# First MLA head pair: the two value-tile evacuations are moved from VectorE to ScalarE, and the surrounding VectorE steps are reordered

A Trainium2 kernel in raw Bass, reviewed for correctness before it was run.

## The reference

~~~python
import math
import jax, jax.numpy as jnp
from jax import lax
import numpy as np
D_MODEL = 1024
BATCH = 1
SEQ = 512
DEPTH = 2
CHUNK = 64
Q_BLOCK = 128
N_MIXERS = 2
N_A = (DEPTH + 1) // 2
N_B = DEPTH // 2
MLA_HEADS = 8
MLA_NOPE = 128
MLA_ROPE = 64
MLA_V = 128
MLA_Q_RANK = 384
MLA_KV_RANK = 256
MLA_IN = MLA_Q_RANK + MLA_KV_RANK + MLA_ROPE
ROPE_THETA = 10000.0
DIFF_HEADS = 8
DIFF_HEAD_DIM = 64
DIFF_V = 2 * DIFF_HEAD_DIM
DIFF_IN = 3 * DIFF_HEADS * 2 * DIFF_HEAD_DIM
D_FF = -(-8 * D_MODEL // (3 * 256)) * 256
ALPHA = (2 * DEPTH) ** 0.25
BETA = (8 * DEPTH) ** -0.25
LN_EPS = 1e-5
RMS_EPS = 1e-6
NEG_BIG = -1e30
def _layernorm(x, g, b):
    x32 = x.astype(jnp.float32)
    mu = jnp.mean(x32, axis=-1, keepdims=True)
    var = jnp.mean(jnp.square(x32 - mu), axis=-1, keepdims=True)
    y = (x32 - mu) * lax.rsqrt(var + LN_EPS) * g.astype(jnp.float32) + b.astype(jnp.float32)
    return y.astype(x.dtype)
def _rmsnorm(x, g):
    x32 = x.astype(jnp.float32)
    y = x32 * lax.rsqrt(jnp.mean(jnp.square(x32), axis=-1, keepdims=True) + RMS_EPS)
    return (y * g.astype(jnp.float32)).astype(x.dtype)
def _chunk_mask(q_start, seq):
    q_idx = q_start + jnp.arange(Q_BLOCK)
    k_idx = jnp.arange(seq)
    return (k_idx[None, :] // CHUNK) <= (q_idx[:, None] // CHUNK)
def _rope_tables(seq, dtype):
    inv_freq = ROPE_THETA ** (-jnp.arange(0, MLA_ROPE, 2, dtype=jnp.float32) / MLA_ROPE)
    ang = jnp.arange(seq, dtype=jnp.float32)[:, None] * inv_freq[None, :]
    return jnp.cos(ang).astype(dtype), jnp.sin(ang).astype(dtype)
def _apply_rope(x, cos, sin):
    x1, x2 = jnp.split(x, 2, axis=-1)
    return jnp.concatenate([x1 * cos - x2 * sin, x1 * sin + x2 * cos], axis=-1)
def _to_blocks(t, n_blocks):
    b = t.shape[0]
    t = t.reshape((b, n_blocks, Q_BLOCK) + t.shape[2:])
    return jnp.moveaxis(t, 1, 0)
def _from_blocks(t):
    t = jnp.moveaxis(t, 0, 1)
    return t.reshape((t.shape[0], t.shape[1] * t.shape[2]) + t.shape[3:])
def _mla_mixer(x, w_in, g_q, g_kv, w_uq, w_ukv, w_o):
    b, s, _ = x.shape
    h = x @ w_in
    c_q, c_kv, k_rope = jnp.split(h, [MLA_Q_RANK, MLA_Q_RANK + MLA_KV_RANK], axis=-1)
    c_q = _rmsnorm(c_q, g_q)
    c_kv = _rmsnorm(c_kv, g_kv)
    q = (c_q @ w_uq).reshape(b, s, MLA_HEADS, MLA_NOPE + MLA_ROPE)
    q_nope, q_rope = q[..., :MLA_NOPE], q[..., MLA_NOPE:]
    kv = (c_kv @ w_ukv).reshape(b, s, MLA_HEADS, MLA_NOPE + MLA_V)
    k_nope, v = kv[..., :MLA_NOPE], kv[..., MLA_NOPE:]
    cos, sin = _rope_tables(s, x.dtype)
    q_rope = _apply_rope(q_rope, cos[:, None, :], sin[:, None, :])
    k_rope = _apply_rope(k_rope, cos, sin)
    scale = (MLA_NOPE + MLA_ROPE) ** -0.5
    n_blocks = s // Q_BLOCK
    def block(args):
        i, qn_b, qr_b = args
        logits = (jnp.einsum('bqhd,bkhd->bhqk', qn_b, k_nope, preferred_element_type=jnp.float32)
                  + jnp.einsum('bqhd,bkd->bhqk', qr_b, k_rope, preferred_element_type=jnp.float32))
        logits = jnp.where(_chunk_mask(i * Q_BLOCK, s), logits * scale, NEG_BIG)
        p = jax.nn.softmax(logits, axis=-1)
        o = jnp.einsum('bhqk,bkhd->bqhd', p.astype(v.dtype), v, preferred_element_type=jnp.float32)
        return o.astype(x.dtype)
    o = lax.map(block, (jnp.arange(n_blocks), _to_blocks(q_nope, n_blocks), _to_blocks(q_rope, n_blocks)))
    o = _from_blocks(o).reshape(b, s, MLA_HEADS * MLA_V)
    return o @ w_o
def _diff_mixer(x, w_in, lam_q1, lam_k1, lam_q2, lam_k2, g_sub, w_o, lambda_init):
    b, s, _ = x.shape
    qk_w = DIFF_HEADS * 2 * DIFF_HEAD_DIM
    h = x @ w_in
    q, k, v = jnp.split(h, [qk_w, 2 * qk_w], axis=-1)
    q = q.reshape(b, s, DIFF_HEADS, 2, DIFF_HEAD_DIM)
    k = k.reshape(b, s, DIFF_HEADS, 2, DIFF_HEAD_DIM)
    v = v.reshape(b, s, DIFF_HEADS, DIFF_V)
    f32 = jnp.float32
    lam = (jnp.exp(jnp.sum(lam_q1.astype(f32) * lam_k1.astype(f32)))
           - jnp.exp(jnp.sum(lam_q2.astype(f32) * lam_k2.astype(f32))) + lambda_init)
    slopes = jnp.exp2(-8.0 * jnp.arange(1, DIFF_HEADS + 1, dtype=f32) / DIFF_HEADS)
    scale = DIFF_HEAD_DIM ** -0.5
    n_blocks = s // Q_BLOCK
    k_pos = jnp.arange(s)
    def block(args):
        i, q_b = args
        q_pos = i * Q_BLOCK + jnp.arange(Q_BLOCK)
        dist = jnp.abs(q_pos[:, None] - k_pos[None, :]).astype(f32)
        logits = jnp.einsum('bqhmd,bkhmd->bmhqk', q_b, k, preferred_element_type=f32) * scale
        logits = logits - slopes[:, None, None] * dist
        logits = jnp.where(_chunk_mask(i * Q_BLOCK, s), logits, NEG_BIG)
        p = jax.nn.softmax(logits, axis=-1)
        a = p[:, 0] - lam * p[:, 1]
        o = jnp.einsum('bhqk,bkhe->bqhe', a.astype(v.dtype), v, preferred_element_type=f32)
        return o.astype(x.dtype)
    o = lax.map(block, (jnp.arange(n_blocks), _to_blocks(q, n_blocks)))
    o = _from_blocks(o)
    o = _rmsnorm(o, g_sub) * (1.0 - lambda_init)
    return o.reshape(b, s, DIFF_HEADS * DIFF_V) @ w_o
def _swiglu(x, w_gu, w_down):
    gate, up = jnp.split(x @ w_gu, 2, axis=-1)
    return (jax.nn.silu(gate) * up) @ w_down
def first_inputs(seed: int = 0) -> dict:
    key = jax.random.key(seed)
    ks = jax.random.split(key, 24)
    n = jax.random.normal
    f = jnp.float32
    d = D_MODEL
    return {
        "x": n(ks[0], (BATCH, SEQ, d), f),
        "mla_w_in": n(ks[1], (N_A, d, MLA_IN), f) * d ** -0.5,
        "mla_g_q": 1.0 + 0.02 * n(ks[2], (N_A, MLA_Q_RANK), f),
        "mla_g_kv": 1.0 + 0.02 * n(ks[3], (N_A, MLA_KV_RANK), f),
        "mla_w_uq": n(ks[4], (N_A, MLA_Q_RANK, MLA_HEADS * (MLA_NOPE + MLA_ROPE)), f) * MLA_Q_RANK ** -0.5,
        "mla_w_ukv": n(ks[5], (N_A, MLA_KV_RANK, MLA_HEADS * (MLA_NOPE + MLA_V)), f) * MLA_KV_RANK ** -0.5,
        "mla_w_o": n(ks[6], (N_A, MLA_HEADS * MLA_V, d), f) * (MLA_HEADS * MLA_V) ** -0.5 * BETA,
        "diff_w_in": n(ks[7], (N_B, d, DIFF_IN), f) * d ** -0.5,
        "diff_lam_q1": 0.1 * n(ks[8], (N_B, DIFF_HEAD_DIM), f),
        "diff_lam_k1": 0.1 * n(ks[9], (N_B, DIFF_HEAD_DIM), f),
        "diff_lam_q2": 0.1 * n(ks[10], (N_B, DIFF_HEAD_DIM), f),
        "diff_lam_k2": 0.1 * n(ks[11], (N_B, DIFF_HEAD_DIM), f),
        "diff_g_sub": 1.0 + 0.02 * n(ks[12], (N_B, DIFF_V), f),
        "diff_w_o": n(ks[13], (N_B, DIFF_HEADS * DIFF_V, d), f) * (DIFF_HEADS * DIFF_V) ** -0.5 * BETA,
        "ln_mix_g": 1.0 + 0.02 * n(ks[14], (DEPTH, d), f),
        "ln_mix_b": 0.02 * n(ks[15], (DEPTH, d), f),
        "ffn_w_gu": n(ks[16], (DEPTH, d, 2 * D_FF), f) * d ** -0.5,
        "ffn_w_down": n(ks[17], (DEPTH, D_FF, d), f) * D_FF ** -0.5 * BETA,
        "ln_ffn_g": 1.0 + 0.02 * n(ks[18], (DEPTH, d), f),
        "ln_ffn_b": 0.02 * n(ks[19], (DEPTH, d), f),
    }
def first_block(x, mla_w_in, mla_g_q, mla_g_kv, mla_w_uq, mla_w_ukv, mla_w_o,
              diff_w_in, diff_lam_q1, diff_lam_k1, diff_lam_q2, diff_lam_k2, diff_g_sub, diff_w_o,
              ln_mix_g, ln_mix_b, ffn_w_gu, ffn_w_down, ln_ffn_g, ln_ffn_b):
    h = x
    for i in range(DEPTH):
        j = i // N_MIXERS
        if i % N_MIXERS == 0:
            mix = _mla_mixer(h, mla_w_in[j], mla_g_q[j], mla_g_kv[j], mla_w_uq[j], mla_w_ukv[j], mla_w_o[j])
        else:
            lambda_init = 0.8 - 0.6 * math.exp(-0.3 * i)
            mix = _diff_mixer(h, diff_w_in[j], diff_lam_q1[j], diff_lam_k1[j], diff_lam_q2[j], diff_lam_k2[j],
                              diff_g_sub[j], diff_w_o[j], lambda_init)
        h = _layernorm(ALPHA * h + mix, ln_mix_g[i], ln_mix_b[i])
        h = _layernorm(ALPHA * h + _swiglu(h, ffn_w_gu[i], ffn_w_down[i]), ln_ffn_g[i], ln_ffn_b[i])
    return h
N_EVEN = (DEPTH + 1) // 2
N_ODD = DEPTH // 2
D_A = D_MODEL // 2
A_CONV = 3
D_B = D_MODEL // 2
POOL_WINDOWS = (2, 4, 8, 16)
POOL_GROUPS = len(POOL_WINDOWS)
POOL_GC = D_B // POOL_GROUPS
EV_IN = 3 * D_A + D_B
EV_MIX = D_A + D_B
D_C = D_MODEL // 2
HEAD_DIM = 64
H_C = D_C // HEAD_DIM
D_D = D_MODEL // 2
D_CONV = 31
OD_IN = 3 * D_C + H_C + 2 * D_D
OD_MIX = D_C + D_D
D_FF_2 = int(math.ceil((8 * D_MODEL / 3) / 256) * 256)
ALPHA_2 = (2.0 * DEPTH) ** 0.25
BETA_2 = (8.0 * DEPTH) ** -0.25
def layer_norm(x, g, b):
    x32 = x.astype(jnp.float32)
    mu = jnp.mean(x32, axis=-1, keepdims=True)
    var = jnp.mean(jnp.square(x32 - mu), axis=-1, keepdims=True)
    y = (x32 - mu) * lax.rsqrt(var + LN_EPS)
    return (y * g.astype(jnp.float32) + b.astype(jnp.float32)).astype(x.dtype)
def causal_dwconv(x, w):
    k = w.shape[0]
    return lax.conv_general_dilated(
        x, w[:, None, :].astype(x.dtype), window_strides=(1,), padding=[(k - 1, 0)],
        dimension_numbers=("NWC", "WIO", "NWC"), feature_group_count=x.shape[-1])
def short_gated_conv(p_a, conv_w):
    b_gate = p_a[..., :D_A]
    c_gate = p_a[..., D_A:2 * D_A]
    val = p_a[..., 2 * D_A:]
    return b_gate * causal_dwconv(c_gate * val, conv_w)
def multiscale_pool(u, w_grp, scale):
    bsz, s, _ = u.shape
    u32 = u.astype(jnp.float32).reshape(bsz, s, POOL_GROUPS, POOL_GC)
    cs = jnp.cumsum(u32, axis=1)
    pos = jnp.arange(s)
    pooled = []
    for g, win in enumerate(POOL_WINDOWS):
        c = cs[:, :, g]
        lagged = jnp.pad(c, ((0, 0), (win, 0), (0, 0)))[:, :s]
        cnt = jnp.minimum(pos + 1, win).astype(jnp.float32)[None, :, None]
        pooled.append((c - lagged) / cnt)
    pooled = (jnp.stack(pooled, axis=2) - u32).astype(u.dtype)
    y = jnp.einsum("bsgc,gcd->bsgd", pooled, w_grp).reshape(bsz, s, D_B)
    return y * scale
def forgetting_attention(q, k, v, log_f):
    s_len = q.shape[1]
    cum = jnp.cumsum(log_f.astype(jnp.float32), axis=1).transpose(0, 2, 1)
    scale = 1.0 / math.sqrt(HEAD_DIM)
    outs = []
    for blk in range(s_len // Q_BLOCK):
        q0, q1 = blk * Q_BLOCK, (blk + 1) * Q_BLOCK
        logits = jnp.einsum("bqhd,bkhd->bhqk", q[:, q0:q1], k[:, :q1]).astype(jnp.float32) * scale
        logits = logits + cum[:, :, q0:q1, None] - cum[:, :, None, :q1]
        mask = jnp.arange(q0, q1)[:, None] >= jnp.arange(q1)[None, :]
        logits = jnp.where(mask[None, None], logits, -1e30)
        probs = jax.nn.softmax(logits, axis=-1).astype(v.dtype)
        outs.append(jnp.einsum("bhqk,bkhd->bqhd", probs, v[:, :q1]))
    return jnp.concatenate(outs, axis=1)
def conformer_conv(p_d, dw_w, dw_b, cn_g, cn_b):
    h = p_d[..., :D_D] * jax.nn.sigmoid(p_d[..., D_D:])
    h = causal_dwconv(h, dw_w) + dw_b
    h = layer_norm(h, cn_g, cn_b)
    return jax.nn.silu(h)
def even_mixer(x, w_in, conv_w, pool_w, pool_scale, w_out):
    p = x @ w_in
    y_a = short_gated_conv(p[..., :3 * D_A], conv_w)
    y_b = multiscale_pool(p[..., 3 * D_A:], pool_w, pool_scale)
    return jnp.concatenate([y_a, y_b], axis=-1) @ w_out
def odd_mixer(x, w_in, forget_b, dw_w, dw_b, cn_g, cn_b, w_out):
    bsz, s, _ = x.shape
    p = x @ w_in
    q = p[..., :D_C].reshape(bsz, s, H_C, HEAD_DIM)
    k = p[..., D_C:2 * D_C].reshape(bsz, s, H_C, HEAD_DIM)
    v = p[..., 2 * D_C:3 * D_C].reshape(bsz, s, H_C, HEAD_DIM)
    log_f = jax.nn.log_sigmoid((p[..., 3 * D_C:3 * D_C + H_C] + forget_b).astype(jnp.float32))
    y_c = forgetting_attention(q, k, v, log_f).reshape(bsz, s, D_C)
    y_d = conformer_conv(p[..., 3 * D_C + H_C:], dw_w, dw_b, cn_g, cn_b)
    return jnp.concatenate([y_c, y_d], axis=-1) @ w_out
def swiglu(x, w_in, w_out):
    h = x @ w_in
    return (jax.nn.silu(h[..., :D_FF_2]) * h[..., D_FF_2:]) @ w_out
def second_inputs(seed: int = 0) -> dict:
    key = jax.random.key(seed)
    ks = jax.random.split(key, 24)
    f32 = jnp.float32
    nrm = lambda k, shape, s: jax.random.normal(k, shape, f32) * s
    x = jax.random.normal(ks[0], (BATCH, SEQ, D_MODEL), f32)
    ev_w_in = nrm(ks[1], (N_EVEN, D_MODEL, EV_IN), D_MODEL ** -0.5)
    ev_conv_w = nrm(ks[2], (N_EVEN, A_CONV, D_A), A_CONV ** -0.5)
    ev_pool_w = nrm(ks[3], (N_EVEN, POOL_GROUPS, POOL_GC, POOL_GC), POOL_GC ** -0.5)
    ev_pool_scale = 1.0 + nrm(ks[4], (N_EVEN, D_B), 0.1)
    ev_w_out = nrm(ks[5], (N_EVEN, EV_MIX, D_MODEL), EV_MIX ** -0.5 * BETA_2)
    col_scale = jnp.ones((OD_IN,), f32).at[2 * D_C:3 * D_C].set(BETA_2)
    od_w_in = nrm(ks[6], (N_ODD, D_MODEL, OD_IN), D_MODEL ** -0.5) * col_scale
    od_forget_b = jax.random.uniform(ks[7], (N_ODD, H_C), f32, 1.0, 4.0)
    od_dw_w = nrm(ks[8], (N_ODD, D_CONV, D_D), D_CONV ** -0.5)
    od_dw_b = nrm(ks[9], (N_ODD, D_D), 0.02)
    od_cn_g = 1.0 + nrm(ks[10], (N_ODD, D_D), 0.05)
    od_cn_b = nrm(ks[11], (N_ODD, D_D), 0.02)
    od_w_out = nrm(ks[12], (N_ODD, OD_MIX, D_MODEL), OD_MIX ** -0.5 * BETA_2)
    ln_mix_g = 1.0 + nrm(ks[13], (DEPTH, D_MODEL), 0.05)
    ln_mix_b = nrm(ks[14], (DEPTH, D_MODEL), 0.02)
    ln_ffn_g = 1.0 + nrm(ks[15], (DEPTH, D_MODEL), 0.05)
    ln_ffn_b = nrm(ks[16], (DEPTH, D_MODEL), 0.02)
    ffn_w_in = nrm(ks[17], (DEPTH, D_MODEL, 2 * D_FF_2), D_MODEL ** -0.5)
    ffn_w_out = nrm(ks[18], (DEPTH, D_FF_2, D_MODEL), D_FF_2 ** -0.5 * BETA_2)
    return {"x": x, "ev_w_in": ev_w_in, "ev_conv_w": ev_conv_w, "ev_pool_w": ev_pool_w,
            "ev_pool_scale": ev_pool_scale, "ev_w_out": ev_w_out, "od_w_in": od_w_in,
            "od_forget_b": od_forget_b, "od_dw_w": od_dw_w, "od_dw_b": od_dw_b,
            "od_cn_g": od_cn_g, "od_cn_b": od_cn_b, "od_w_out": od_w_out,
            "ln_mix_g": ln_mix_g, "ln_mix_b": ln_mix_b, "ln_ffn_g": ln_ffn_g,
            "ln_ffn_b": ln_ffn_b, "ffn_w_in": ffn_w_in, "ffn_w_out": ffn_w_out}
def second_block(x, ev_w_in, ev_conv_w, ev_pool_w, ev_pool_scale, ev_w_out, od_w_in,
              od_forget_b, od_dw_w, od_dw_b, od_cn_g, od_cn_b, od_w_out,
              ln_mix_g, ln_mix_b, ln_ffn_g, ln_ffn_b, ffn_w_in, ffn_w_out):
    for layer in range(DEPTH):
        i = layer // 2
        if layer % 2 == 0:
            mix = even_mixer(x, ev_w_in[i], ev_conv_w[i], ev_pool_w[i], ev_pool_scale[i], ev_w_out[i])
        else:
            mix = odd_mixer(x, od_w_in[i], od_forget_b[i], od_dw_w[i], od_dw_b[i],
                            od_cn_g[i], od_cn_b[i], od_w_out[i])
        x = layer_norm(ALPHA_2 * x + mix, ln_mix_g[layer], ln_mix_b[layer])
        x = layer_norm(ALPHA_2 * x + swiglu(x, ffn_w_in[layer], ffn_w_out[layer]),
                       ln_ffn_g[layer], ln_ffn_b[layer])
    return x
def setup_inputs(seed=0):
    out = dict(first_inputs(seed))
    for name, value in second_inputs(seed + 1).items():
        if name != "x":
            out[name + "_2"] = value
    return out
def reference(
    x, mla_w_in, mla_g_q, mla_g_kv, mla_w_uq, mla_w_ukv, mla_w_o, diff_w_in, diff_lam_q1,
    diff_lam_k1, diff_lam_q2, diff_lam_k2, diff_g_sub, diff_w_o, ln_mix_g, ln_mix_b, ffn_w_gu,
    ffn_w_down, ln_ffn_g, ln_ffn_b, ev_w_in_2, ev_conv_w_2, ev_pool_w_2, ev_pool_scale_2,
    ev_w_out_2, od_w_in_2, od_forget_b_2, od_dw_w_2, od_dw_b_2, od_cn_g_2, od_cn_b_2,
    od_w_out_2, ln_mix_g_2, ln_mix_b_2, ln_ffn_g_2, ln_ffn_b_2, ffn_w_in_2, ffn_w_out_2,
):
    x = first_block(
        x, mla_w_in, mla_g_q, mla_g_kv, mla_w_uq, mla_w_ukv, mla_w_o, diff_w_in, diff_lam_q1,
        diff_lam_k1, diff_lam_q2, diff_lam_k2, diff_g_sub, diff_w_o, ln_mix_g, ln_mix_b,
        ffn_w_gu, ffn_w_down, ln_ffn_g, ln_ffn_b,
    )
    return second_block(
        x, ev_w_in_2, ev_conv_w_2, ev_pool_w_2, ev_pool_scale_2, ev_w_out_2, od_w_in_2,
        od_forget_b_2, od_dw_w_2, od_dw_b_2, od_cn_g_2, od_cn_b_2, od_w_out_2, ln_mix_g_2,
        ln_mix_b_2, ln_ffn_g_2, ln_ffn_b_2, ffn_w_in_2, ffn_w_out_2,
    )
_drawn_inputs = setup_inputs
def setup_inputs(seed=0):
    import zlib
    import numpy as np
    out = dict(_drawn_inputs(seed))
    spreads = {}
    factors = {'mla_g_q': 8.0,
     'mla_g_kv': 8.0,
     'diff_lam_k1': 8.0,
     'diff_lam_q2': 8.0,
     'diff_g_sub': 23.6,
     'od_forget_b_2': 39.016,
     'od_dw_b_2': 8.0,
     'od_cn_g_2': 6.058,
     'od_cn_b_2': 8.0,
     'ev_pool_scale_2': 3.378}
    for name, (base, spread) in spreads.items():
        noise = np.random.default_rng([zlib.crc32(name.encode()), seed]).standard_normal(out[name].shape)
        drawn = base * np.exp(spread * noise) if base else spread * noise
        out[name] = __import__('jax').numpy.asarray(drawn.astype(out[name].dtype))
    for name, factor in factors.items():
        out[name] = (out[name] * factor).astype(out[name].dtype)
    return out
~~~

## The kernel before

This version passed the check below.

Parts that the change does not touch are left out, as marked.

~~~python
import itertools
import math
from contextlib import ExitStack
import concourse.bass as bass
import numpy as np
from concourse import mybir
F32 = mybir.dt.float32
F32R = mybir.dt.float32r
ALU = mybir.AluOpType
ACT = mybir.ActivationFunctionType
P = 128
S = 512
NB = S // P
D = 1024
KD = D // P
D_FF = 2816
HID = (12, 10)
QR, KVR = 384, 256
ROPE, NOPE = 64, 128
RING = 6144
HALF = 512
ALPHA = 4.0 ** 0.25
LN_EPS, RMS_EPS = 1e-5, 1e-6
NEG = -1e30
GLU_BANKS = ((0, 1), (0, 1), (2, 0), (1, 2))
BIG = 3.0e38
MLA_SCALE = (NOPE + ROPE) ** -0.5
HD_SCALE = 64 ** -0.5
LAMBDA_INIT = 0.8 - 0.6 * math.exp(-0.3)
TAPS = 31
CONV_BANK = (7, 4, 5, 3)
DIAGONALS = 4
COUNTS = (D // 2, QR, KVR, P)
WINDOWS = (2, 4, 8, 16)
PADC, PADW = TAPS - 1, 16
PADDING = (56, 136)
# ... lines 37 to 41 left out
NPAR = _n
# ... lines 43 to 46 left out
NCON = _n
RCOL = {"cos": 0, "sin": S, "mask": 2 * S}
OUT = (2048,) * 4
DOWN = ((4, 4, 4), (2, 4, 4))
STREAM = [("mla_in", (3072, 3072)), ("mla_pair", (2176,) * 4), ("mla_o", OUT), ("ffn0", None),
# ... lines 52 to 55 left out
PLACED = {("mla_o", 1): 4096, ("od_f", 0): 4096, ("od_glu", 1): 4096}
# ... lines 57 to 80 left out
UNITS = unit_table()
SEMS = 4
FIRST_UNIT = {}
for _u, (_name, _i, _size, _off, _over) in enumerate(UNITS):
    FIRST_UNIT.setdefault(_name, _u)
NORM_LOADS = [FIRST_UNIT[_name] + _n for _name, _n in (("ffn0_gu", 0), ("ffn0_gu", 5), ("diff_in", 6), ("ffn1_gu", 5), ("ev_in", 5),
                                                         ("ffn2_gu", 5), ("ffn3_gu", 0), ("ffn3_gu", 5))]
LATENTS = 5
STEPS = [(t, k) for t in range(3) for k in range(KD)]
LATE_V = {2: 4, 4: 5, 6: 6, 7: 7}
# ... lines 91 to 96 left out
DIFF_SLOTS = [head_slots(h) for h in range(7)]
ODD_SLOTS = (STEPS[0:4], STEPS[4:6], STEPS[6:10], STEPS[10:12], STEPS[12:16], STEPS[16:18], STEPS[18:21], STEPS[21:24])
ODD_SETS = ((0, 1, 4, 5), (6, 7, 2, 3))
MLA_K = (2, 2, 2, 2, 3, 3, 3)
MLA_STEPS = [(t, k) for t in range(7) for k in range(MLA_K[t])]
MLA_SLOTS = (MLA_STEPS[0:3], MLA_STEPS[3:5], MLA_STEPS[5:8], MLA_STEPS[8:9], MLA_STEPS[9:12], MLA_STEPS[12:13], MLA_STEPS[13:17], [])
# ... lines 103 to 111 left out
def build(nc, x, xT, par, con, rcon, gb, w, out):
    ctx = ExitStack()
    with ctx:
        def sb(name, shape, dt=F32, stack=ctx):
            return stack.enter_context(nc.sbuf_tensor(name, shape, dt))
        def sem(name):
            return ctx.enter_context(nc.semaphore(name))
# ... lines 119 to 135 left out
        CL = sb("CL", [P, 5, S], F32R, idle)
        mVT = [sb(f"mVT{m}", [P, S], F32, idle) for m in range(2)]
        idle.close()
        X = sb("X", [P, NB, D])
# ... lines 140 to 148 left out
        GB = sb("GB", [P, 2 * D])
        XH = sb("XH", [P, KD, S], F32R)
        XL = sb("XL", [P, KD, S], F32R)
# ... lines 152 to 168 left out
        HH = sb("HH", [P, HID[0], S], F32R, ph)
        HL = sb("HL", [P, HID[0], S], F32R, ph)
# ... lines 171 to 187 left out
        CH = sb("CH", [P, 5, S], F32R, ph)
        KR = sb("KR", [P, S], F32, ph)
# ... lines 190 to 195 left out
        early_stack.close()
        mQN = [[sb(f"mQN{i}{m}", [P, S], F32, ph) for m in range(2)] for i in range(2)]
        mKN = [[sb(f"mKN{i}{m}", [P, S], F32, ph) for m in range(2)] for i in range(2)]
        mQR = [sb(f"mQR{i}", [P, S], F32, ph) for i in range(2)]
# ... lines 200 to 204 left out
        YH = sb("YH", [P, KD, S], F32R, ph)
        YL = sb("YL", [P, KD, S], F32R, ph)
# ... lines 207 to 214 left out
        EY = sb("EY", [P, KD, S], F32, ph)
        ec = shift
        EP = sb("EP", [P, 4, S], F32, ph)
        EPH = sb("EPH", [P, 4, S], F32R, ph)
        EPL = sb("EPL", [P, 4, S], F32R, ph)
# ... lines 220 to 223 left out
        EAH = sb("EAH", [P, 4, S], F32R, ph)
        EAL = sb("EAL", [P, 4, S], F32R, ph)
# ... lines 226 to 265 left out
        gate_rows = nc.dram_tensor("gate_rows", (8, S), F32, kind="Internal").ap()
        ph.close()
        bank = [ctx.enter_context(nc.psum_tensor(f"bank{i}", [P, S], F32)) for i in range(8)]
# ... lines 269 to 275 left out
        w_used = sem("w_used")
        tile_done = sem("tile_done")
        tile_free = sem("tile_free")
        gate_done = sem("gate_done")
        aux_done = sem("aux_done")
# ... lines 281 to 372 left out
            for u in range(2, len(UNITS)):
                load(u)
                if u == FIRST_UNIT["mla_o"] + 2:
                    sp.wait_ge(w_used, FIRST_UNIT["mla_o"])
                    for t in range(NB):
                        sp.dma_start(X[:, t, :], x[t]).then_inc(x_in, 16)
                if u in NORM_LOADS:
                    load_norm(norms.n)
                    norms.add()
            for t in range(NB):
                for d in range(2):
                    sp.wait_ge(xn_ready, 8 * 7 + 2 * t + d + 1)
                    sp.dma_start(out[t, :, d * HALF:(d + 1) * HALF], X[:, t, d * HALF:(d + 1) * HALF]).then_inc(stored, 16)
            sp.wait_ge(stored, 16 * 2 * NB)
        @block.scalar
        def _(act):
            unit, tiles, srcs, auxf, gates, small = (Count() for _ in range(6))
            def split_w(n=1):
                for _ in range(n):
                    name, i, size, off, overlaps = UNITS[unit.n]
                    arrivals = unit.n // SEMS + (1 if unit.n % SEMS else 0)
                    act.wait_ge(raw_ready[unit.n % SEMS], 16 * arrivals)
                    if overlaps >= 0:
                        act.wait_ge(w_used, overlaps + 1)
                    act.copy(whi[:, off:off + size], raw[:, off:off + size]).then_inc(hi_ready, 1)
                    unit.add()
            def split_x(dst, src):
                act.wait_ge(src_ready, srcs.at(1))
                act.copy(dst, src).then_inc(act_hi, 1)
                srcs.add()
            def split_at(dst, src, sem_, value):
                act.wait_ge(sem_, value)
                act.copy(dst, src).then_inc(act_hi, 1)
            halves = Count()
            earlies = Count()
            def layer_norm(banks, early):
                for t in range(NB):
                    if t == 3 and early:
                        split_w()
                    for d in range(2):
                        act.wait_ge(xt_done, halves.at(1))
                        act.copy(XH[:, 4 * d:4 * d + 4, t * P:(t + 1) * P],
                                 bank[banks[(2 * t + d) % 4]][:].rearrange("p (k q) -> p k q", q=P)).then_inc(xh_ready, 1)
                        halves.add()
            def ffn(last=False):
                split_w(2)
                for t in range(NB):
                    act.wait_ge(tile_done, tiles.at(t + 1))
                    act.activation(silt[:, t, :], bank[4 + t][:, 0:2 * P], ACT.Silu).then_inc(gate_done, 1)
                tiles.add(NB)
                gates.add(NB)
                for half in range(2):
                    n = HID[half]
                    for j in range(0 if half else 2, n):
                        split_w()
                        i = gates.n % 2
                        act.wait_ge(tile_done, tiles.at(1))
                        if gates.n >= 2:
                            act.wait_ge(tile_free, tiles.at(-2))
                        act.activation(sil[i][:], bank[2 * i][:], ACT.Silu).then_inc(gate_done, 1)
                        gates.add()
                        tiles.add(2)
                        act.wait_ge(tile_free, tiles.at())
                        act.copy(HH[:, j, :], hf[i][:]).then_inc(act_hi, 1)
                        if half == 0 and j == 2:
                            for e in range(2):
                                earlies.add()
                                act.wait_ge(et_done, earlies.at())
                                act.copy(HH[:, e, :], bank[4 + e][:]).then_inc(eh_ready, 1)
                    if half == 0:
                        split_w(6)
                    else:
                        split_w(4 if last else 5)
            chunk = 3 * P
            for k in range(KD):
                act.wait_ge(first_in[k], 32)
                act.copy(whi[:, k * chunk:(k + 1) * chunk], raw[:, k * chunk:(k + 1) * chunk])\
                   .then_inc(first_hi if k < KD - 1 else hi_ready, 1)
                act.copy(XH[:, k, :], xs[:, k, :]).then_inc(x_high, 1)
            unit.add()
            act.wait_ge(raw_ready[1], 16)
            for half in (slice(3072, 4608), slice(4608, 6144)):
                act.copy(whi[:, half], raw[:, half]).then_inc(second_hi, 1)
            unit.add()
            split_w()
            act.wait_ge(small_pe, 1)
            act.activation(lam[:, 4:6], bank[4][:, 0:2], ACT.Exp).then_inc(small_act, 1)
            small.add()
            for j in (3, 4, 0, 1, 2):
                split_x(CH[:, j, :], Cf[:, j, :])
            tiles.add(6)
            def exp_rows(A, i, m, qb, col):
                act.wait_ge(aux_free, auxf.at(1))
                row = A["L"][i][m][:, 0:(qb + 1) * P]
                act.activation(row, row, ACT.Exp, bias=A["negmax"][:, col:col + 1], scale=-1.0,
                               accum_out=A["rowsum"][:, col:col + 1]).then_inc(exp_done, 1)
                auxf.add()
            rows_, trx, vax, recx, probs = (Count() for _ in range(5))
            def exp_row(row, negcol, sumcol, out=None):
                rows_.add()
                act.wait_ge(lg_free, rows_.at())
                act.activation(row if out is None else out, row, ACT.Exp, bias=negcol, scale=-1.0, accum_out=sumcol).then_inc(exp_done, 1)
            def sums_inverted():
                recx.add()
                act.wait_ge(rec_ready, recx.at())
            def scale_row(row, col):
                act.activation(row, row, ACT.Copy, scale=col).then_inc(p_ready, 1)
                probs.add()
            def keep_p(pt, b, qb):
                n = (qb + 1) * P
                trx.add()
                act.wait_ge(tr_done, trx.at())
                act.copy(pt[:, 0:qb + 1, qb * P:n], bank[b][:, 0:n].rearrange("p (k q) -> p k q", q=P)).then_inc(tr_free, 1)
            split_w()
            tiles.add(5)
            for m in range(2):
                act.wait_ge(tile_done, tiles.at(1))
                act.wait_ge(tile_free, tiles.at())
                act.copy(mQN[0][m][:], bank[(3, 0)[m]][:]).then_inc(tile_free, 1)
                tiles.add()
            def mla_high(p):
                for m in range(2):
                    vax.add()
                    act.wait_ge(va_done, vax.at())
                    act.copy(XH[:, 2 * p + m, :], bank[6 + m][:]).then_inc(oh_ready, 1)
            for s in range(17):
                p, qb = divmod(s, 4)
                if s < 16:
                    for m in range(2):
                        c = 2 * (s % 2) + m
                        exp_row(mL[s % 2][m][:, 0:(qb + 1) * P], negmax[:, c:c + 1], rowsum[:, c:c + 1])
                    sums_inverted()
                    for m in range(2):
                        c = 2 * (s % 2) + m
                        scale_row(mL[s % 2][m][:, 0:(qb + 1) * P], rinv[:, c:c + 1])
                if qb == 0 and s < 16:
                    vax.add(2)
                if qb == 1 and p:
                    mla_high(p - 1)
                for m in range(2) if s else ():
                    keep_p(mPT[m], 6 + m, (s - 1) % 4)
                if qb == 1 and p < 3 or s in (12, 13):
                    split_w()
                if p < 3 and qb == 3:
                    tiles.add(7)
            mla_high(3)
            split_w(2)
            layer_norm((0, 1, 2, 3), True)
            ffn()
            layer_norm((4, 5, 6, 7), True)
            split_w()
            tiles.add(6)
            def distances(h):
                slope = CCOL["slopes"] + h
                act.activation(dB[h % 2][:], dist, ACT.Copy, scale=cons[:, slope:slope + 1]).then_inc(db_ready, 1)
            def high_head(h):
                vax.add()
                act.wait_ge(va_done, vax.at())
                act.activation(YH[:, h, :], bank[7][:], ACT.Copy, scale=gsub[:]).then_inc(oh_ready, 1)
            def second_map(s, n):
                return bank[3][:, 0:n] if s < 28 else bank[5][:, 0:n] if s == 31 else None
            distances(0)
            split_w()
            for s in range(33):
                h, j = divmod(s, 4)
                if s < 32:
                    n, c = (j + 1) * P, 2 * (s % 2)
                    exp_row(dL[s % 2][0][:, 0:n], negmax[:, c:c + 1], rowsum[:, c:c + 1])
                    act.wait_ge(p_ready, probs.at())
                    exp_row(dL[s % 2][1][:, 0:n], negmax[:, c + 1:c + 2], rowsum[:, c + 1:c + 2], second_map(s, n))
                    probs.add()
                    if j == 0 and h in LATE_V or j == 1 and h:
                        vax.add()
                if s:
                    keep_p(dPT, 6, (s - 1) % 4)
                if j == 2 and h < 7:
                    distances(h + 1)
                if j == 3 and h:
                    high_head(h - 1)
                if s == 31:
                    split_w()
                if j == 0 and h < 7 or s in (28, 30):
                    split_w()
            tiles.add(18)
            vax.add()
            high_head(7)
            split_w()
            layer_norm((0, 1, 2, 3), True)
            ffn()
            layer_norm((4, 5, 6, 7), True)
            split_w()
            for t in range(NB):
                act.wait_ge(tile_done, tiles.at(t + 1))
                act.copy(ect[:, t, :], bank[t][:, 0:2 * P]).then_inc(ec_ready, 1)
            split_w(3)
            for j in range(4):
                split_x(EPH[:, j, :], EP[:, j, :])
            tiles.add(12)
            split_w(3)
            for j in range(4):
                split_at(EPH[:, j, :], EY[:, 4 + j, :], tile_free, tiles.at(j + 1))
            tiles.add(4)
            split_w(2)
            tiles.add(4)
            for j in range(4):
                split_at(EAH[:, j, :], EY[:, j, :], tile_free, tiles.at(j - 3))
            split_w(3)
            layer_norm((0, 1, 2, 3), True)
            ffn()
            layer_norm((4, 5, 6, 7), True)
# ... lines 583 to 589 left out
            def sigmoid(i):
                act.wait_ge(tile_done, tiles.at(2))
                act.wait_ge(tile_free, tiles.at())
                act.activation(fsig[:], bank[GLU_BANKS[i][1]][:], ACT.Sigmoid).then_inc(gate_done, 1)
                gates.add()
                tiles.add(2)
            act.copy(cwH[:], parm[:, PCOL["dw_w"]:PCOL["dw_w"] + 4 * TAPS:4]).then_inc(cw_hi, 1)
            split_w()
            for t in range(NB):
                act.wait_ge(tile_done, tiles.at(t + 1))
                act.activation(sgt[:, t, :], bank[t][:, 2 * P:4 * P], ACT.Sigmoid).then_inc(gate_done, 1)
            gates.add(NB)
            tiles.add(NB)
            split_w()
            act.wait_ge(gz_done, 1)
            act.copy(fz[1][:, PADC:], bank[5][:]).then_inc(z_kept, 1)
            act.wait_ge(gz_done, 2)
            act.copy(fzH[:, PADC:], bank[6][:]).then_inc(z_high, 1)
            act.wait_ge(cw_lo, 1)
            diagonals(range(0, 20))
            split_w()
            tiles.add(1)
            act.wait_ge(tile_free, tiles.at())
            act.activation(lfa[:], lfz[:], ACT.Abs).then_inc(small_act, 1)
            small.add()
# ... lines 615 to 621 left out
            def keep_conv(i, sem_, value):
# ... lines 623 to 625 left out
                else:
                    ins = act.copy(fC[:, i, :], bank[CONV_BANK[i]][:])
                ins.then_inc(conv_kept, 1)
            def keep_rows(t):
                act.wait_ge(to_rows, t + 1)
                act.copy(fz[t][:, 0:S], bank[3][:]).then_inc(rows_kept, 1)
            def keep_cols(c):
                act.wait_ge(to_cols, c + 1)
                act.copy(fC[:, c, :], bank[3][:]).then_inc(cols_kept, 1)
            def gate_biases(p):
                for m in range(2):
# ... lines 637 to 652 left out
            def odd_high(k):
                vax.add()
                act.wait_ge(va_done, vax.at())
                act.copy((fYH if k < 2 else XH)[:, k, :], bank[6][:]).then_inc(oh_ready, 1)
            for s in range(17):
                p, qb = divmod(s, 4)
# ... lines 659 to 694 left out
                if s == 12:
                    act.wait_ge(tile_free, tiles.at())
                if s in (12, 13):
                    for k in ((4, 5), (6, 7))[s - 12]:
# ... lines 699 to 706 left out
        def _(pool):
# ... lines 708 to 716 left out
            def relay_split():
                pool.wait_ge(dve_split, 1)
                pool.memset(relay[:], 0.0).then_inc(lo_ready, 1)
                unit.add()
            def split_x(dst, src, hi):
                pool.wait_ge(act_hi, his.at(1))
                pool.tensor_tensor(dst, src, hi.bitcast(F32), ALU.subtract).then_inc(act_lo, 1)
                his.add()
            vars_, norms = Count(), Count()
# ... lines 726 to 811 left out
        def _(pe):
# ... lines 813 to 828 left out
            def tile_end(ins, b):
                ins.then_inc(tile_done, 1)
                tiles.add()
                freed[b] = (tile_free, tiles.n)
            def product(out, off, xh, xl, start, stop):
                release(pe.matmul(out, whi[:, off:off + P], xh, start=start, stop=False))
# ... lines 835 to 909 left out
            def v_transposes(b, src, ready):
                pe.wait_ge(tile_free, ready)
                claim(b)
                for i in range(NB):
# ... lines 914 to 1005 left out
            def early_transposes():
                pe.wait_ge(tile_free, tiles.at(-2))
                for e in range(2):
                    claim(4 + e)
# ... lines 1010 to 1029 left out
            OUT_KS = (range(0, 4), range(4, 8))
# ... lines 1031 to 1163 left out
            for s in range(16):
                p, qb = divmod(s, 4)
                i, n = p % 2, (qb + 1) * P
                if qb == 0:
                    pe.wait_ge(tile_free, tiles.at())
                    pe.wait_ge(rope_ready, p + 2)
                    off = begin_unit()
                if s == 14:
                    off = begin_unit()
                for m in range(2):
                    claim(4 + m)
                    pe.matmul(bank[4 + m][:, 0:n], mQN[i][m][:, qb * P:n], mKN[i][m][:, 0:n], start=True, stop=False)
                for m in range(2):
                    half = slice(64 * m, 64 * m + 64)
                    logit_end(pe.matmul(bank[4 + m][:, 0:n], mQR[i][half, qb * P:n], KR[half, 0:n], start=False, stop=True), 4 + m)
                if qb == 0:
                    for m in range(2):
                        v_transposes(6 + m, mVT[m], tiles.at())
                if qb == 1 and p:
                    mla_attend(p - 1)
# ... lines 1184 to 1231 left out
            for s in range(32):
                h, j = divmod(s, 4)
                i, n = h % 2, (j + 1) * P
                if j == 0:
                    pe.wait_ge(tile_free, tiles.at(-1 if h in (2, 4, 6) else 0))
                    off = begin_unit()
                if s == 30:
# ... lines 1239 to 1287 left out
            tile(0, [off + 2 * k * P for k in range(KD)])
            pe.wait_ge(tile_free, tiles.at(-1))
            for e in range(2):
                claim(4 + e)
# ... lines 1292 to 1351 left out
            for k in range(KD):
                if k == 3:
                    pe.wait_ge(tile_free, gated)
                    z_transposes()
                ins = product(bank[2][:], off + k * P, XH[:, k, :], XL[:, k, :], k == 0, k == KD - 1)
# ... lines 1357 to 1371 left out
            for s in range(16):
                p, qb = divmod(s, 4)
                i, n = p % 2, (qb + 1) * P
                if qb == 0:
                    pe.wait_ge(tile_free, tiles.at())
                    off = begin_unit()
                claim(4)
# ... lines 1379 to 1416 left out
        def _(dve):
# ... lines 1418 to 1423 left out
            def take(op, n=1):
                dve.wait_ge(tile_done, tiles.at(n))
                op().then_inc(tile_free, n)
                tiles.add(n)
            def take_aux(op):
                dve.wait_ge(aux_done, aux.at(1))
                op().then_inc(aux_free, 1)
                aux.add()
            def copy_tile(dst, b):
                take(lambda: dve.tensor_copy(dst, bank[b][:]))
            def from_pe():
                outs.add()
# ... lines 1436 to 1534 left out
                recs.add()
            def logits(A, i, m, qb, col, b, bias, scale):
                n = (qb + 1) * P
                dve.wait_ge(aux_done, aux.at(1))
                aux.add()
                dve.tensor_tensor_reduce(
                    out=A["L"][i][m][:, 0:n], in0=bank[b][:, 0:n], in1=bias[:, S - n:S], scale=-scale, scalar=BIG,
                    op0=ALU.add, op1=ALU.min, accum_out=A["negmax"][:, col:col + 1]).then_inc(aux_free, 1)
            def normalise(A, i, qb, col):
                n = (qb + 1) * P
                exps.add()
                dve.wait_ge(exp_done, exps.at())
                link(dve.reciprocal(A["rinv"][:, col:col + 1], A["rowsum"][:, col:col + 1]))
                row = A["L"][i][0][:, 0:n]
                dve.tensor_scalar(row, row, A["rinv"][:, col:col + 1], None, ALU.mult).then_inc(p_ready, 1)
            def keep_transposed(A, qb):
                n = (qb + 1) * P
                take_aux(lambda: dve.tensor_copy(A["PT"][:, 0:qb + 1, qb * P:n],
                                                 bank[6][:, 0:n].rearrange("p (k q) -> p k q", q=P)))
            def keep_values(dst, b=6):
                take_aux(lambda: dve.tensor_copy(dst[:].rearrange("p k d -> p (k d)"), bank[b][:]))
            for k in range(KD):
                part = slice(3 * P * k, 3 * P * (k + 1))
                if k < KD - 1:
                    dve.wait_ge(first_hi, k + 1)
                else:
                    dve.wait_ge(hi_ready, 1)
                dve.tensor_tensor(wlo[:, part], raw[:, part], whi[:, part].bitcast(F32), ALU.subtract)\
                   .then_inc(first_lo if k < KD - 1 else lo_ready, 1)
                dve.wait_ge(x_high, k + 1)
                dve.tensor_tensor(XL[:, k, :], xs[:, k, :], XH[:, k, :].bitcast(F32), ALU.subtract).then_inc(x_split, 1)
            for i, half in enumerate((slice(3072, 4608), slice(4608, 6144))):
                dve.wait_ge(second_hi, i + 1)
                ins = dve.tensor_tensor(wlo[:, half], raw[:, half], whi[:, half].bitcast(F32), ALU.subtract)
            ins.then_inc(dve_split, 1)
            dve.wait_ge(par_in, 48)
            dve.tensor_tensor(lam[:, 0:2], parm[:, PCOL["lam"]:PCOL["lam"] + 4:2], parm[:, PCOL["lam"] + 1:PCOL["lam"] + 4:2],
                              ALU.mult).then_inc(small_dve, 1)
            dve.tensor_scalar(gsub[:], pcol("g_sub"), 1.0 - LAMBDA_INIT, None, ALU.mult)
            cosT, sinT, maskT = (rtab[:, RCOL[n]:RCOL[n] + S] for n in ("cos", "sin", "mask"))
            def rope(dst, b):
                dve.wait_ge(tile_done, tiles.at(1))
                for q in range(4):
                    a, o = 32 * q, 32 * (q ^ 1)
                    dve.tensor_tensor(shift[o:o + 32, :], bank[b][a:a + 32, :], sinT[a:a + 32, :], ALU.mult).then_inc(step, 1)
                    steps.add()
                take(lambda: dve.tensor_tensor(dst[:], bank[b][:], cosT, ALU.mult))
                dve.wait_ge(step, steps.at())
                dve.wait_ge(tile_free, tiles.at())
                dve.tensor_tensor(dst[:], dst[:], shift[:], ALU.add).then_inc(rope_ready, 1)
            def latent_tile(j, b, dst, begin, end):
                c = Cf[:, j, :]
                dve.wait_ge(tile_done, tiles.at(1))
                link(dve.tensor_copy(c, bank[b][:]))
                take(lambda: dve.tensor_tensor((dst if begin else sqt)[:], c, bank[b][:], ALU.mult))
                if not begin:
                    dve.wait_ge(tile_free, tiles.at())
                    ins = dve.tensor_tensor(dst[:], dst[:], sqt[:], ALU.add)
                    if end:
                        ins.then_inc(norm_in, 1)
                    else:
                        link(ins)
            def latents(js, b):
                for j in js:
                    dve.scalar_tensor_tensor(Cf[:, j, :], Cf[:, j, :], pcol("g_c", j), bank[b][:], ALU.mult, ALU.mult)\
                       .then_inc(src_ready, 1)
            def low_latents(js):
                for j in js:
                    dve.wait_ge(act_hi, (3, 4, 5, 1, 2)[j])
                    dve.tensor_tensor(CL[:, j, :], Cf[:, j, :], CH[:, j, :].bitcast(F32), ALU.subtract).then_inc(latent_lo, 1)
            ropes = Count()
            ropes.add()
            def mla_tile(i, t):
                b = (2, 3, 0, 1, 2, 3, 0)[t]
                if t == 4:
                    dve.wait_ge(rope_ready, ropes.at())
                    rope(mQR[i], b)
                    ropes.add()
                else:
                    copy_tile((mKN[i][0], mKN[i][1], mVT[0], mVT[1], None, mQN[i][0], mQN[i][1])[t][:], b)
            latent_tile(3, 0, sq[0], True, False)
            latent_tile(4, 1, sq[0], False, True)
            rope(KR, 2)
            mean_square_root(5, RMS_EPS)
            latent_tile(0, 3, sq[1], True, False)
            from_pe()
            latents((3, 4), 7)
            low_latents((3, 4))
            latent_tile(1, 0, sq[1], False, False)
            latent_tile(2, 1, sq[1], False, True)
            for t in range(2):
                mla_tile(0, t)
            mean_square_root(5, RMS_EPS)
            for t in (2, 3):
                mla_tile(0, t)
            from_pe()
            latents((0, 1), 6)
            low_latents((0,))
            latents((2,), 6)
            low_latents((1, 2))
            mla_tile(0, 4)
            tiles.add(2)
            for s in range(17):
                p, qb = divmod(s, 4)
                i, c = p % 2, 2 * (s % 2)
                for m in range(2) if s < 16 else ():
                    n = (qb + 1) * P
                    row_logits(mL[s % 2][m][:, 0:n], 4 + m, n, maskT, MLA_SCALE, negmax[:, c + m:c + m + 1])
                for m in range(2) if qb == 0 and p < 4 else ():
                    take_value(lambda: dve.tensor_copy(mV[i][m][:].rearrange("p k d -> p (k d)"), bank[6 + m][:]))
                if s < 16:
                    inverse_sums(c)
                if qb == 1 and p or s == 16:
                    for m in range(2):
                        low_value(2 * (p - 1) + m, 6 + m)
                for t in finished(MLA_SLOTS[2 * qb] + MLA_SLOTS[2 * qb + 1], MLA_K) if p < 3 else ():
                    mla_tile((p + 1) % 2, t)
            dve.wait_ge(x_in, 16 * NB)
            out_projection()
            ffn()
            smalls.add()
            dve.wait_ge(small_act, smalls.at())
            link(dve.tensor_tensor(lam[:, 6:7], lam[:, 5:6], lam[:, 4:5], ALU.subtract))
            link(dve.tensor_scalar(lam[:, 7:8], lam[:, 6:7], -LAMBDA_INIT, None, ALU.add))
            def weights_of_row(s, j):
                n, c, i, e = (j + 1) * P, 2 * (s % 2), s % 2, s % (2 * NB)
                exps.add(2)
                dve.wait_ge(exp_done, exps.at())
                link(dve.reciprocal(rinv[:, c + 1:c + 2], rowsum[:, c + 1:c + 2]))
                link(dve.tensor_scalar(ratio[:, i:i + 1], rowsum[:, c:c + 1], rinv[:, c + 1:c + 2], lam[:, 7:8], ALU.mult, ALU.mult))
                second = bank[3] if s < 28 else bank[5] if s == 31 else dL[i][1]
                dve.scalar_tensor_tensor(dL[i][0][:, 0:n], second[:, 0:n], ratio[:, i:i + 1], dL[i][0][:, 0:n],
                                         ALU.mult, ALU.add).then_inc(p_ready, 1)
                link(dve.tensor_scalar(es[:, e:e + 1], rowsum[:, c:c + 1], rowsum[:, c:c + 1], RMS_EPS, ALU.mult, ALU.mult))
            def head_squares(h):
                e = NB * (h % 2)
                dve.wait_ge(va_done, vas.at(1))
                for t in range(NB):
                    ins = dve.bn_stats(stats[:, t, 0, :], bank[7][:, t * P:(t + 1) * P])
                link(ins)
                means, spreads = stats[:, :, 0, 1:6:3], stats[:, :, 0, 2:6:3]
                link(dve.scalar_tensor_tensor(moment[:], means, P / 2.0, means, ALU.mult, ALU.mult))
                link(dve.tensor_tensor(moment[:], moment[:], spreads, ALU.add))
                link(dve.tensor_tensor(tvar[:], moment[:, :, 0], moment[:, :, 1], ALU.add))
                dve.scalar_tensor_tensor(st[:, 2 * NB:3 * NB], tvar[:], 1.0 / P, es[:, e:e + NB], ALU.mult, ALU.add).then_inc(var_ready, 1)
                roots.add()
            def head_rows(h):
                dve.wait_ge(root_ready, roots.at())
                take_value(lambda: dve.tensor_tensor(dO[:], bank[7][:].rearrange("p (t d) -> p t d", d=P),
                                                     root[:].unsqueeze(2).to_broadcast([P, NB, P]), ALU.mult))
            def low_head(h):
                ohs.add()
                dve.wait_ge(oh_ready, ohs.at())
                take_value(lambda: dve.scalar_tensor_tensor(YL[:, h, :], bank[7][:], gsub[:], YH[:, h, :].bitcast(F32), ALU.mult, ALU.subtract))
            for t in range(NB):
                copy_tile(dVS[:, t, :], t)
            copy_tile(dQ[0][:], 0)
            copy_tile(dK[0][:], 1)
            for s in range(32):
                h, j = divmod(s, 4)
                n, c = (j + 1) * P, 2 * (s % 2)
                if j == 0:
                    dve.wait_ge(db_ready, h + 1)
                for m in range(2):
                    row_logits(dL[s % 2][m][:, 0:n], 4 + m, n, dB[h % 2], HD_SCALE, negmax[:, c + m:c + m + 1])
                if j < 3:
                    weights_of_row(s, j)
                if j == 0 and h in LATE_V:
                    take_value(lambda: dve.tensor_copy(dV[LATE_V[h] % 2][:].rearrange("p k d -> p (k d)"), bank[7][:]))
                if h:
                    if j == 1:
                        head_squares(h - 1)
                    if j == 2:
                        head_rows(h - 1)
                for t in finished(DIFF_SLOTS[h][2 * j] + DIFF_SLOTS[h][2 * j + 1], (KD,) * 3) if h < 7 else ():
                    copy_tile((dVT, dQ[1 - h % 2], dK[1 - h % 2])[t][:], t)
                if j == 3:
                    weights_of_row(s, j)
                if h and j == 3:
                    low_head(h - 1)
            head_squares(7)
            head_rows(7)
            low_head(7)
            out_projection()
            ffn()
# ... lines 1720 to 1725 left out
            def pool_tile(i):
                if i:
                    dve.wait_ge(src_ready, pooled + i)
                take(lambda: dve.tensor_copy(eu[0][:, PADW:], bank[i][:]))
                dve.wait_ge(tile_free, tiles.at())
                src = eu[0]
                for d in range(i + 1):
                    dst = eu[1 + d % 2]
                    link(dve.tensor_tensor(dst[:, PADW:], src[:, PADW:], src[:, PADW - 2 ** d:PADW - 2 ** d + S], ALU.add))
                    src = dst
                link(dve.scalar_tensor_tensor(EP[:, i, PADW:], src[:, 2 * PADW:], 1.0 / WINDOWS[i], eu[0][:, 2 * PADW:], ALU.mult, ALU.subtract))
                link(dve.tensor_tensor(EP[:, i, 0:PADW], src[:, PADW:2 * PADW], cons[:, CCOL["invcnt"] + 16 * i:CCOL["invcnt"] + 16 * i + 16], ALU.mult))
# ... lines 1738 to 1753 left out
            for i in (2, 3):
                b = (6, 4)[i - 2]
                copy_tile(ec[:], b)
                dve.wait_ge(tile_free, tiles.at())
                take(lambda: dve.tensor_tensor(ez[:, 2:2 + S], bank[b + 1][:], ec[:], ALU.mult))
                dve.wait_ge(tile_free, tiles.at())
                conv_tile(i)
            los.add(4)
# ... lines 1762 to 1772 left out
            def glu(i):
                dve.wait_ge(gate_done, gates.at(1))
                gates.add()
                take(lambda: dve.tensor_tensor(fz[i][:, PADC:], fsig[:], bank[GLU_BANKS[i][0]][:], ALU.mult), 2)
                dve.wait_ge(tile_free, tiles.at())
            taps_left = [(i, k) for i in range(1, 4) for k in range(TAPS)]
            def taps(n):
# ... lines 1780 to 1965 left out
def kernel(**inputs):
# ... lines 1967 to 1975 left out
    ap = {k: nc.dram_tensor(k, v.shape, F32, kind="ExternalInput").ap() for k, v in arrays.items()}
    out = nc.dram_tensor("out", (NB, P, D), F32, kind="ExternalOutput").ap()
# ... lines 1978 to 1981 left out
~~~

## The change

In the MLA prologue VectorE carries the tile evacuations, the latent normalisation and the low-part splits, so the change takes two PSUM evacuations off it. ScalarE copies `mVT[0]` and `mVT[1]` for head pair 0 out of banks 0 and 1 through a new helper `keep_tile`, which also serves the existing `mQN[0]` copies. VectorE skips those two tiles with `tiles.add(2)` and runs the second `mean_square_root` one tile earlier, so the query latents are normalised sooner.

~~~diff
--- before.py
+++ after.py
@@ -459,9 +459,16 @@
             act.activation(lam[:, 4:6], bank[4][:, 0:2], ACT.Exp).then_inc(small_act, 1)
             small.add()
             for j in (3, 4, 0, 1, 2):
                 split_x(CH[:, j, :], Cf[:, j, :])
-            tiles.add(6)
+            tiles.add(8)
+            def keep_tile(dst, b):
+                act.wait_ge(tile_done, tiles.at(1))
+                act.wait_ge(tile_free, tiles.at())
+                act.copy(dst[:], bank[b][:]).then_inc(tile_free, 1)
+                tiles.add()
+            for m in range(2):
+                keep_tile(mVT[m], m)
             def exp_rows(A, i, m, qb, col):
                 act.wait_ge(aux_free, auxf.at(1))
                 row = A["L"][i][m][:, 0:(qb + 1) * P]
                 act.activation(row, row, ACT.Exp, bias=A["negmax"][:, col:col + 1], scale=-1.0,
@@ -483,14 +490,11 @@
                 trx.add()
                 act.wait_ge(tr_done, trx.at())
                 act.copy(pt[:, 0:qb + 1, qb * P:n], bank[b][:, 0:n].rearrange("p (k q) -> p k q", q=P)).then_inc(tr_free, 1)
             split_w()
-            tiles.add(5)
+            tiles.add()
             for m in range(2):
-                act.wait_ge(tile_done, tiles.at(1))
-                act.wait_ge(tile_free, tiles.at())
-                act.copy(mQN[0][m][:], bank[(3, 0)[m]][:]).then_inc(tile_free, 1)
-                tiles.add()
+                keep_tile(mQN[0][m], (3, 0)[m])
             def mla_high(p):
                 for m in range(2):
                     vax.add()
                     act.wait_ge(va_done, vax.at())
@@ -1621,13 +1625,12 @@
             latents((3, 4), 7)
             low_latents((3, 4))
             latent_tile(1, 0, sq[1], False, False)
             latent_tile(2, 1, sq[1], False, True)
-            for t in range(2):
-                mla_tile(0, t)
+            mla_tile(0, 0)
             mean_square_root(5, RMS_EPS)
-            for t in (2, 3):
-                mla_tile(0, t)
+            mla_tile(0, 1)
+            tiles.add(2)
             from_pe()
             latents((0, 1), 6)
             low_latents((0,))
             latents((2,), 6)
~~~

## The check

The check is the build for the chip, then a run in the instruction-level simulator with its race detector on. The run must end, and the outputs must be finite and agree with the reference within bounds. The ways it can end:

A. it passes
B. a data race: two accesses to the same memory (SBUF, PSUM or DRAM) that nothing orders, a PSUM bank conflict among them
C. a semaphore race: a wait that different increments can meet, or an increment or clear that is not ordered with a wait and can change what the wait sees
D. deadlock or hang: instructions wait on each other for ever, whether the build finds the cycle, the simulator stops, or the run times out
E. NaN or inf turns up in an output or on the way
F. wrong values: finite, but they differ from the reference by more than the check allows
G. a read of memory that was never written or still holds another tile's data, or an access out of bounds
H. the build refuses the kernel: no space, an operand or instruction that the hardware rules do not allow, or a check of the builder such as low-precision accumulation
I. the chip stops the program with an error

## The review, before the run

**Tile numbering.** The latent phase uses tiles 1 to 6, on banks 0, 1, 2, 3, 0, 1. Pair 0 then takes tiles 7 to 13 on `(2, 3, 0, 1, 2, 3, 0)`: mKN0, mKN1, mVT0, mVT1, mQR, mQN0, mQN1.
- ScalarE: `tiles.add(8)`, two `keep_tile` calls (tiles 9 and 10), `tiles.add()` to 11, then tiles 12 and 13. The total is still 13.
- VectorE: 6, plus tiles 7 and 8, `tiles.add(2)` to 10, rope as tile 11, `tiles.add(2)` to 13.
- `keep_tile(mVT[m], m)` reads banks 0 and 1, which are the right ones.

**Deadlock.** ScalarE's first new wait needs `tile_done` 9 and `tile_free` 8.
- Tiles 9 and 10 claim banks released at tiles 5 and 6. VectorE takes tile 8 before `latents((0, 1), 6)`.
- Pair 0 uses unit 2, which is split before this point, so the later `split_w()` holds nothing up.
- Running `mean_square_root` before tile 8 is taken should not block PE, because the bank-5 sum follows `norm_in`. The PE lines are hidden here, but no visible bank claim contradicts this.

**Data.** `mVT` is F32 and a ScalarE copy from PSUM keeps the value. PE reads it in `v_transposes` after `tile_free` reaches 13. Pair 1's VectorE writes to `mVT` follow PE tiles issued later. These are safe.

**Order of `tile_free` increments: the least trusted place.** This counter identifies a released tile only if its increments happen in tile order. Before the change that held:
- VectorE made increments 1 to 11.
- ScalarE waited for 11 before making 12 and 13.
- VectorE's 14 needs a PE tile issued after PE's `pe.wait_ge(tile_free, tiles.at())` at `s == 0`.

Now ScalarE makes 9 and 10 and VectorE makes 11. ScalarE is ordered after VectorE's 8 by `act.wait_ge(tile_free, tiles.at())`. The opposite handover is missing.

`mla_tile(0, 4)` waits for `rope_ready` (VectorE's own) and enters `rope`, which waits for `tile_done` 11. It then increments `tile_free` inside `take`. Its `dve.wait_ge(tile_free, tiles.at())` stands after that increment.

PE does not supply the order either.
- Tile 11 is on bank 2, last released at count 7.
- It needs CH and CL 0 to 2. Those depend on ScalarE's five `split_x` copies, which precede `keep_tile` in ScalarE's program.
- So `tile_done` 11 says nothing about ScalarE's releases of tiles 9 and 10.

Consequences in numbers:
- With VectorE's eight increments plus tile 11's, `tile_free` can be 9 while bank 0 is still being copied.
- PE's claim of bank 0 for tile 13 waits for 9, so tile 11's release can meet that wait in place of tile 9's. PE could then overwrite mVT0's source.
- ScalarE's own second wait, for 9, has the same two possible sources.

**Likely timing.** The Trainium skill's ScalarE page gives about 186 + 0.833·N ns for an ACTIVATE with immediate operands, so two 512-column copies take roughly 1.2 µs. VectorE must still finish the last low latent, wait for PE's tile 11 and run four shift products before its release. ScalarE therefore normally wins, and the numbers would come out right. A detector that judges ordering rather than one schedule should still object.

The code elsewhere takes care over such handovers. `relay_split` has Pool wait for `dve_split` before it raises `lo_ready`, and the old mQN copies wait for 11 before incrementing. What is missing here is a VectorE wait for `tile_free` 10 before the rope's release.

A: 0.25, B: 0.06, C: 0.62, D: 0.03, E: 0.005, F: 0.015, G: 0.01, H: 0.005, I: 0.005.

Forecast: C.

## The result

The version failed with a semaphore race.

~~~text
SemaphoreRace: DVE (I-14682) increments semaphore 112:tile_free from 10 to 11 and is not ordered after Activation (I-529)'s wait for it >= 9, which can be met by Activation (I-526) (incremented it to 9) and also by this update: on hardware the wait may pass after either.
~~~

## The repair

A later version passed the same check. Against the failing version:

~~~diff
--- before.py
+++ after.py
@@ -1629,18 +1629,19 @@
             mla_tile(0, 0)
             mean_square_root(5, RMS_EPS)
             mla_tile(0, 1)
             tiles.add(2)
             from_pe()
             latents((0, 1), 6)
             low_latents((0,))
             latents((2,), 6)
             low_latents((1, 2))
+            dve.wait_ge(tile_free, tiles.at())
             mla_tile(0, 4)
             tiles.add(2)
             for s in range(17):
                 p, qb = divmod(s, 4)
                 i, c = p % 2, 2 * (s % 2)
                 for m in range(2) if s < 16 else ():
                     n = (qb + 1) * P
                     row_logits(mL[s % 2][m][:, 0:n], 4 + m, n, maskT, MLA_SCALE, negmax[:, c + m:c + m + 1])
                 for m in range(2) if qb == 0 and p < 4 else ():
~~~

## Why

`tile_free` is one counter that stands for many tiles. A wait for `tile_free >= n` means "tile n is released" if the increments come in tile order; out of order, another tile's release can meet it. The change split a run of increments over two engines and ordered only one of the two new handovers.

**Counts on VectorE.** The first six tiles (five latent tiles and the `KR` rope) bring its count to 6. `mla_tile(0, 0)` and `mla_tile(0, 1)` are tiles 7 and 8. `tiles.add(2)` steps over 9 and 10, and `mla_tile(0, 4)` is tile 11.

**Counts on ScalarE.** `tiles.add(8)` brings it to 8.
- The first `keep_tile` waits for `tile_free` 8 and its copy raises the counter to 9.
- The second `keep_tile` reaches `act.wait_ge(tile_free, tiles.at())` with the count at 9, and its copy raises the counter to 10.

**The message.** The Activation wait for `>= 9` is the one in the second `keep_tile`. I-526, which "incremented it to 9", is the copy in the first. The DVE increment from 10 to 11 is tile 11's release, made by `take` inside `rope`.

ScalarE is ordered after VectorE's tile 8, because its first `keep_tile` waits for 8. Nothing visible orders VectorE after ScalarE's 9 and 10:
- Before that release `rope` waits for `tile_done` 11. The call waits for `rope_ready`, which VectorE raises itself.
- The wait `dve.wait_ge(tile_free, tiles.at())` in `rope` stands behind the increment.
- `low_latents` waits on `act_hi`, which comes from `split_x` copies that precede `keep_tile`.

So the counter can go from 8 to 9 by VectorE's release of tile 11 while `mVT[0]` is still being copied. In the simulated run ScalarE came first, which is why the text says "from 10 to 11". The report concerns the missing order; it does not show that this run computed a wrong value.

**A second wait with the same weakness.** `tile_end` records `freed[b] = (tile_free, tiles.n)`. Pair 0 uses banks `(2, 3, 0, 1, 2, 3, 0)`, so tile 9 leaves bank 0 with the value 9, and tile 13 needs bank 0 again. If `claim`, whose body is left out, waits for that value, PE's claim can also be met by tile 11's release. The tool text names only ScalarE's wait.

**The repair.** The one added line, `dve.wait_ge(tile_free, tiles.at())` before `mla_tile(0, 4)`, waits with the count at 10. Ten can be reached only by VectorE's eight increments and ScalarE's two, since ScalarE's 12 and 13 wait for 11. ScalarE's wait for 9 precedes its increment to 10 in its own program, so VectorE's 11 is now ordered after that wait.

This cures the cause: the increments are again in tile order, so PE's recorded value for bank 0 is sound too. Deleting ScalarE's second wait instead might have quieted this report, but would have left PE's recorded value for bank 0 as ambiguous as before (not run).

The move of `mean_square_root`, the new counts in `tiles.add(8)` and `tiles.add()`, and the bank arguments play no part. They stayed as they were in the version that passed.

**Not settled:** whether any timing reaches the bad order, and what the added wait costs VectorE. A wait placed later, just before the release in `rope`, would give the same order (not run).

## On a chip

The reported wait alone looks harmless: if it passes early, ScalarE only begins a copy of another bank to another buffer. By the code, if `claim` waits for the value in `freed`, PE could start tile 13 into bank 0 while ScalarE still reads it, and the Trainium skill's PSUM page says such an overlap raises a collision error and mostly gives the reader wrong data. That needs VectorE to release tile 11 before ScalarE finishes its first copy, which no run shows.

## The review in hindsight

The review was right, in letter and in cause. The deciding step was to list, for each increment of `tile_free`, the engine that makes it, and then to test both handovers: "The opposite handover is missing." It closed the likely escape through PE by noting that the ScalarE work behind tile 11's CH and CL operands is the `split_x` copies, which precede `keep_tile`. It also saw that `rope`'s own wait stands after the increment.

It named the very wait the tool reported ("ScalarE's own second wait, for 9, has the same two possible sources") and the repair ("a VectorE wait for `tile_free` 10 before the rope's release"). Its guess that ScalarE would normally win fits the "from 10 to 11" in the message. It put PE's claim of bank 0 first, and the tool text does not mention that claim. This is a matter of emphasis: the claim remains the place where harm could follow.

## What to carry to other kernels

When work that increments a shared counting semaphore moves from one engine to another, list the increments in order with the engine that makes each. At every change of engine, look for what orders the next engine's increment after the previous engine's last one, whether a direct wait or a chain through another engine; a wait placed after the increment does not serve. Check both directions, because an order for the handover out gives none for the handover back. A count that adds up, or an order that held in one simulated run, does not show that the increments are ordered.
